# A change to a kernel

A Trainium2 kernel in Tile. Each change is traced through the code before it is run; then its result is given, and at the end why.

## The inputs

From the reference program:

~~~python
D_MODEL = 1024
BATCH = 1
SEQ = 1024
DEPTH = 2
DEC_BATCH = 1
DEC_SEQ = 32
PAST_LEN = 512
CHUNK = 64
Q_BLOCK = 128
N_MIXERS = 2
N_SSD = (DEPTH + 1) // 2
N_SB = DEPTH // 2
SSD_EXPAND = 2
D_INNER = SSD_EXPAND * D_MODEL
SSD_HEADDIM = 64
SSD_HEADS = D_INNER // SSD_HEADDIM
SSD_GROUPS = 8
SSD_HPG = SSD_HEADS // SSD_GROUPS
SSD_STATE = 128
SSD_CONV = 4
CONV_DIM = D_INNER + 2 * SSD_GROUPS * SSD_STATE
D_IN_PROJ = 2 * D_INNER + 2 * SSD_GROUPS * SSD_STATE + SSD_HEADS
SB_HEADS = 16
SB_HEADDIM = D_MODEL // SB_HEADS
SB_SCALE = 1.0 / math.sqrt(SB_HEADDIM)
D_FF = 4 * D_MODEL
EPS = 1e-6
kernel_name = 'hybrid_ssd_stickbreaking_stream_step'
_first_inputs = setup_inputs
_narrow_inputs = setup_inputs
~~~

The reference program's inputs, by name, type and shape:

~~~text
x_prompt: float32 [1, 1024, 1024]
x_sample: float32 [1, 32, 1024]
state_ssm: float32 [1, 1, 32, 64, 128]
state_conv: float32 [1, 1, 3, 4096]
cache_k: float32 [1, 1, 512, 16, 64]
cache_v: float32 [1, 1, 512, 16, 64]
norm_mix: float32 [2, 1024]
norm_mlp: float32 [2, 1024]
ssd_in_w: float32 [1, 1024, 6176]
ssd_conv_w: float32 [1, 4, 4096]
ssd_conv_b: float32 [1, 4096]
ssd_dt_bias: float32 [1, 32]
ssd_a_log: float32 [1, 32]
ssd_d: float32 [1, 32]
ssd_norm_w: float32 [1, 2048]
ssd_out_w: float32 [1, 2048, 1024]
sb_qkv_w: float32 [1, 1024, 3072]
sb_q_gain: float32 [1, 64]
sb_k_gain: float32 [1, 64]
sb_out_w: float32 [1, 1024, 1024]
mlp_up: float32 [2, 1024, 4096]
mlp_down: float32 [2, 4096, 1024]
~~~

## The kernel

This version passes the check below.

~~~python
from contextlib import ExitStack
import concourse.bass as bass
import concourse.tile as tile
from concourse import mybir
from concourse._compat import with_exitstack
F32 = mybir.dt.float32
F32R = mybir.dt.float32r
BF16 = mybir.dt.bfloat16
AF = mybir.ActivationFunctionType
ALU = mybir.AluOpType
PSUM = bass.MemoryType.PSUM
D = 1024
SEQ = 1024
DEC = 32
T = SEQ + DEC
KD = D // 128
NG = 3
GW = T // NG
GRP = [slice(g * GW, (g + 1) * GW) for g in range(NG)]
EPS = 1e-6
PAST = 512
C_ONES = 0
C_BLK = 128
C_ID = 256
C_MASK = 384
C_NMIX = 512
C_NMLP = C_NMIX + 16
C_CW = C_NMLP + 16
C_CB = C_CW + 128
C_SC = C_CB + 32
C_DTB = C_SC + 96
C_AL = C_DTB + 1
C_DS = C_AL + 1
C_NW = C_DS + 16
C_QG = C_NW + 16
C_KG = C_QG + 1
C_HALF = C_KG + 1
NC_COLS = C_HALF + 4
def weave(main, side):
    n, m = len(main), len(side)
    j = 0
    for i, f in enumerate(main):
        f()
        want = (i + 1) * m // n
        while j < want:
            side[j]()
            j += 1
    while j < m:
        side[j]()
        j += 1
@with_exitstack
def hybrid_step(ctx: ExitStack, tc: tile.TileContext, xt, cst, cbf, w_in, w_out, w_up0, w_dn0, w_qkv, w_o,
                w_up1, w_dn1, ssm0, ck, cv, y_o, pssm_o, sssm_o, conv_o, pk_o, v_o):
    nc = tc.nc
    ve, sc, gp, te = nc.vector, nc.scalar, nc.gpsimd, nc.tensor
    dma = nc.sync.dma_start
    cp = ctx.enter_context(tc.tile_pool(name="cp", bufs=1))
    ap = ctx.enter_context(tc.tile_pool(name="ap", bufs=1))
    wp = ctx.enter_context(tc.tile_pool(name="wp", bufs=2))
    hx = ctx.enter_context(tc.tile_pool(name="hx", bufs=1))
    dp = ctx.enter_context(tc.tile_pool(name="dp", bufs=1, space=bass.MemoryType.DRAM))
    cs = cp.tile([128, NC_COLS], F32, name="cs", tag="cs")
    cb16 = cp.tile([128, 320], BF16, name="cb16", tag="cb16")
    ident = cs[:, C_ID:C_ID + 128]
    ones = cs[:, C_ONES:C_ONES + 128]
    blk = cs[:, C_BLK:C_BLK + 128]
    def col(c, n=1):
        return cs[:, c:c + n]
    rstd = ap.tile([128, T], F32, name="rstd", tag="rstd")
    xg = {}
    def load_w(src, name, split=True):
        if isinstance(src, bass.AP):
            st = wp.tile([128, 1024], F32, name=f"ws_{name}", tag="ws", bufs=2)
            dma(st, src)
            if not split:
                return st
        else:
            st = src
        hi = wp.tile([128, 1024], F32R, name=f"wh_{name}", tag="wh", bufs=3)
        lo = wp.tile([128, 1024], F32R, name=f"wl_{name}", tag="wl", bufs=3)
        sc.activation(hi, st, AF.Copy)
        ve.tensor_tensor(lo, st, hi.bitcast(F32), op=ALU.subtract)
        return hi, lo
    def gemm(src, xs, pp, evac, name, f0=0, w=None, tag="g", gmajor=False):
        box = {}
        nk = len(xs)
        def start():
            box["w"] = w() if callable(w) else load_w(src, name)
            box["ps"] = [pp.tile([128, 512], F32, name=f"ps_{name}_{g}", tag=tag) for g in range(NG)]
        def kstep(k):
            if k == 0:
                start()
            wh, wl = box["w"]
            xh, xl = xs[k]
            c = k * (1024 // nk) + f0
            for i, (a, b) in enumerate(((wh, xh), (wh, xl), (wl, xh))):
                for g in range(NG):
                    te.matmul(box["ps"][g][:, :GW], a[:, c:c + 128], b[:, GRP[g]],
                              start=(k == 0 and i == 0), stop=(k == nk - 1 and i == 2))
            if k == nk - 1:
                for g in range(NG):
                    evac(g, box["ps"][g][:, :GW])
        def gstep(g, k0):
            if k0 == 0:
                if g == 0:
                    box["w"] = w() if callable(w) else load_w(src, name)
                box["ps"] = pp.tile([128, 512], F32, name=f"ps_{name}_{g}", tag=tag)
            wh, wl = box["w"]
            for k in range(k0, min(k0 + 4, nk)):
                xh, xl = xs[k]
                c = k * (1024 // nk) + f0
                for i, (a, b) in enumerate(((wh, xh), (wh, xl), (wl, xh))):
                    te.matmul(box["ps"][:, :GW], a[:, c:c + 128], b[:, GRP[g]],
                              start=(k == 0 and i == 0), stop=(k == nk - 1 and i == 2))
            if k0 + 4 >= nk:
                evac(g, box["ps"][:, :GW])
        if gmajor:
            return [lambda g=g, k=k: gstep(g, k) for g in range(NG) for k in range(0, nk, 4)]
        return [lambda k=k: kstep(k) for k in range(nk)]
    def run(thunks):
        for f in thunks:
            f()
    def xsplit(d, x, gain, name):
        h = ap.tile([128, T], F32R, name=f"xh_{name}", tag=f"xh{d}")
        l = ap.tile([128, T], F32R, name=f"xl_{name}", tag=f"xl{d}")
        if gain is None:
            sc.activation(h, x, AF.Copy)
            ve.tensor_tensor(l, x, h.bitcast(F32), op=ALU.subtract)
        else:
            sc.activation(h, x, AF.Copy, scale=gain)
            ve.scalar_tensor_tensor(l, x, gain, h.bitcast(F32), op0=ALU.mult, op1=ALU.subtract)
        xg[d] = (h, l)
    def newton(pss, n, out, m, q):
        for g, ps in enumerate(pss):
            ve.tensor_scalar(m[:, GRP[g]], ps[:, :GW], 1.0 / n, EPS, op0=ALU.mult, op1=ALU.add)
        sc.activation(out, m, AF.Ln)
        sc.activation(out, out, AF.Exp, scale=-0.5)
        sc.activation(q, out, AF.Square)
        ve.scalar_tensor_tensor(q, m, -0.5, q, op0=ALU.mult, op1=ALU.mult)
        ve.scalar_tensor_tensor(out, q, 1.5, out, op0=ALU.add, op1=ALU.mult)
    def colsum(pp, tag, lhs, x, name):
        out = []
        for g in range(NG):
            ps = pp.tile([128, 512], F32, name=f"ss_{name}{g}", tag=tag)
            te.matmul(ps[:, :GW], lhs, x[:, GRP[g]], start=True, stop=True)
            out.append(ps)
        return out
    class Norm:
        def __init__(self, gain_col, tp, name, tag="sq", bufs=2):
            self.tp, self.name, self.gain, self.tag, self.bufs = tp, name, gain_col, tag, bufs
            self.n = 0
        def scratch(self, name):
            return self.tp.tile([128, T], F32, name=f"{name}_{self.name}", tag=self.tag, bufs=self.bufs)
        def add(self, d, x):
            xsplit(d, x, col(self.gain + d), f"{self.name}{d}")
            if self.n == 0:
                sc.activation(rstd, x, AF.Square)
            else:
                s = self.scratch(f"sq{d}")
                sc.activation(s, x, AF.Square)
                (ve if self.n == KD - 1 else gp).tensor_tensor(rstd, rstd, s, op=ALU.add)
            self.n += 1
        def finish(self, pp, tag="g"):
            newton(colsum(pp, tag, ones, rstd, self.name), D, rstd, self.scratch("m"), self.scratch("q"))
    def ssd_layer():
        acs_d = dp.tile([32, T], F32, name="acs_d", tag="acs_d")
        een_d = dp.tile([32, 9], F32, name="een_d", tag="een_d")
        yn_d = dp.tile([16, 128, T], F32, name="yn_d", tag="yn_d")
        st = ExitStack()
        with st:
            sp = st.enter_context(tc.tile_pool(name="sp", bufs=1))
            qp = st.enter_context(tc.tile_pool(name="qp", bufs=2))
            first = ExitStack()
            pg = first.enter_context(tc.tile_pool(name="p0", bufs=8, space=PSUM))
            pa = None
            w48 = load_w(w_in[48], "i48", split=False)
            dma(cs, cst)
            nm = Norm(C_NMIX, qp, "n0", tag="cv")
            for d in range(KD):
                x = hx.tile([128, T], F32, name=f"x0_{d}", tag=f"h{d}")
                dma(x, xt[d])
                nm.add(d, x)
            dma(cb16, cbf)
            nm.finish(pg)
            SW = 288
            dtT = sp.tile([128, 9, 32], F32, name="dtT", tag="dtT")
            ddT = sp.tile([128, 9, 32], F32, name="ddT", tag="ddT")
            naT = sp.tile([128, 9, 32], F32, name="naT", tag="naT")
            een = sp.tile([128, 32, 9], F32, name="een", tag="een")
            def P32(n):
                return qp.tile([128, SW], F32, name=n, tag=n, bufs=1)
            v, dt, u, s, s2, q, acs, rs = (P32(n) for n in ("dtv", "dt", "dtu", "dts", "dts2", "dtq", "acs", "rs"))
            ve.memset(v[:, 256:SW], 0.0)
            def dt_evac(g, ps):
                t0, t1 = g * GW, (g + 1) * GW
                for sg in range(5):
                    lo, hi = max(256 * sg, t0), min(256 * sg + 256, t1, T)
                    if lo < hi:
                        p0, c0 = (32 * sg, lo - 256 * sg) if sg < 4 else (0, lo - 768)
                        ve.tensor_tensor(v[p0:p0 + 32, c0:c0 + hi - lo], ps[96:128, lo - t0:hi - t0],
                                         rstd[96:128, lo:hi], op=ALU.mult)
            def dt_chain():
                na = qp.tile([128, 1], F32, name="na", tag="na", bufs=1)
                sc.activation(na, col(C_AL), AF.Exp)
                sc.activation(v, v, AF.Identity, bias=col(C_DTB))
                sc.activation(u, v, AF.Abs)
                sc.activation(u, u, AF.Exp, scale=-1.0)
                ve.tensor_scalar(s, u, 2.0, None, op0=ALU.add)
                ve.reciprocal(s, s)
                ve.tensor_tensor(s, s, u, op=ALU.mult)
                sc.activation(s2, s, AF.Square)
                ve.tensor_scalar(q, s2, 2.0 / 17, 2.0 / 15, op0=ALU.mult, op1=ALU.add)
                for c in (13, 11, 9, 7, 5, 3, 1):
                    ve.tensor_tensor(q, q, s2, op=ALU.mult)
                    ve.tensor_scalar(q, q, 2.0 / c, None, op0=ALU.add)
                ve.tensor_tensor(q, q, s, op=ALU.mult)
                ve.scalar_tensor_tensor(dt, v, 0.0, q, op0=ALU.max, op1=ALU.add)
                ve.tensor_scalar(u, dt, na[:, 0:1], -1.0, op0=ALU.mult, op1=ALU.mult)
                gp.memset(rs, 1.0)
                for c in range(3):
                    gp.memset(rs[:, 128 * c:128 * c + 1], 0.0)
                ve.tensor_tensor_scan(acs, rs, u, 0.0, op0=ALU.mult, op1=ALU.add)
                ee = qp.tile([128, 3], F32, name="ee", tag="ee", bufs=1)
                for c in range(3):
                    n = 128 if c < 2 else 32
                    cc = slice(128 * c, 128 * c + n)
                    last = acs[:, 128 * c + n - 1:128 * c + n]
                    sc.activation(ee[:, c:c + 1], last, AF.Exp)
                    ve.tensor_scalar(s[:, cc], acs[:, cc], last, -1.0, op0=ALU.subtract, op1=ALU.mult)
                for sg in range(4):
                    r = slice(32 * sg, 32 * sg + 32)
                    dma(acs_d[:, 256 * sg:256 * sg + 256], acs[r, 0:256])
                    dma(een_d[:, 2 * sg:2 * sg + 2], ee[r, 0:2])
                dma(acs_d[:, SEQ:], acs[0:32, 256:SW])
                dma(een_d[:, 8:9], ee[0:32, 2:3])
                dma(een, een_d.partition_broadcast(128))
                sc.activation(s, s, AF.Exp)
                ve.tensor_tensor(s, s, dt, op=ALU.mult)
            def dt_tokens():
                for src, dst, scl, n in ((dt, dtT, 1.0, "dt"), (s, ddT, 1.0, "dd"), (acs, naT, -1.0, "na")):
                    ps = pg.tile([128, 512], F32, name=f"tp_{n}", tag="g")
                    for c in range(2):
                        te.transpose(ps[:, 128 * c:128 * c + 128], src[:, 128 * c:128 * c + 128], ident)
                    te.transpose(ps[0:32, 256:288], src[0:32, 256:SW], ident[0:32, 0:32])
                    sc.activation(dst[:, 0:8, :].rearrange("p (s c) h -> p c s h", c=2),
                                  ps[:, 0:256].rearrange("p (c s h) -> p c s h", c=2, h=32), AF.Copy, scale=scl)
                    sc.activation(dst[0:32, 8, :], ps[0:32, 256:288], AF.Copy, scale=scl)
            cwh = sp.tile([128, 160], F32, name="cwh", tag="cwh")
            sc.activation(cwh, cs[:, C_CW:C_CW + 160], AF.Copy, scale=0.5)
            pre = [sp.tile([128, T + 6], F32, name=f"pre{i}", tag=f"pre{i}") for i in range(2)]
            for p in pre:
                ve.memset(p[:, 0:3], 0.0)
            cvo = sp.tile([128, 32, 6], F32, name="cvo", tag="cvo")
            slots = {}
            cnt = [0]
            def conv_tile(g, kind):
                ct = {"x0": 2 * g, "x1": 2 * g + 1, "B": 16 + g, "C": 24 + g}[kind]
                slot = {"B": 0, "C": 1, "x0": 2, "x1": 3}[kind]
                fi = 6 * g + slot
                p = pre[cnt[0] % 2]
                cnt[0] += 1
                def evac(gi, ps):
                    lo, hi = gi * GW, (gi + 1) * GW
                    if hi <= SEQ:
                        ve.tensor_tensor(p[:, 3 + lo:3 + hi], ps, rstd[:, GRP[gi]], op=ALU.mult)
                    else:
                        n = SEQ - lo
                        ve.tensor_tensor(p[:, 3 + lo:3 + SEQ], ps[:, :n], rstd[:, lo:SEQ], op=ALU.mult)
                        ve.tensor_tensor(p[:, 6 + SEQ:], ps[:, n:], rstd[:, SEQ:], op=ALU.mult)
                        post()
                def post():
                    gp.tensor_copy(p[:, 3 + SEQ:6 + SEQ], cs[:, C_SC + 3 * ct:C_SC + 3 * ct + 3])
                    gp.tensor_copy(cvo[:, ct, 0:3], p[:, SEQ:SEQ + 3])
                    gp.tensor_copy(cvo[:, ct, 3:6], p[:, T + 3:T + 6])
                    n = SEQ + 3 + DEC
                    a = qp.tile([128, T + 6], F32, name=f"cv_{g}{kind}", tag="cv", bufs=2)
                    w = [cwh[:, 4 * ct + i:4 * ct + i + 1] for i in range(4)]
                    ve.tensor_scalar(a[:, :n], p[:, 0:n], w[0], cwh[:, 128 + ct:129 + ct], op0=ALU.mult, op1=ALU.add)
                    for i in (1, 2):
                        ve.scalar_tensor_tensor(a[:, :n], p[:, i:i + n], w[i], a[:, :n], op0=ALU.mult, op1=ALU.add)
                    o = hx.tile([128, T], F32, name=f"s_{g}{kind}", tag=f"h{4 * (g % 2) + slot}")
                    ve.scalar_tensor_tensor(o[:, :SEQ], p[:, 3:3 + SEQ], w[3], a[:, :SEQ], op0=ALU.mult, op1=ALU.add)
                    ve.scalar_tensor_tensor(o[:, SEQ:], p[:, 6 + SEQ:], w[3], a[:, SEQ + 3:n], op0=ALU.mult, op1=ALU.add)
                    sc.activation(a[:, :T], o, AF.Tanh)
                    ve.scalar_tensor_tensor(o, a[:, :T], 1.0, o, op0=ALU.add, op1=ALU.mult)
                    slots[g, kind] = o
                return gemm(w_in[fi], [xg[k] for k in range(KD)], pg, evac, f"i{fi}", gmajor=pa is not None)
            def z_tile(g, j):
                fi = 6 * g + 4 + j
                box = {}
                def slot():
                    if g == 7:
                        return hx.tile([128, T], F32, name=f"z_{g}{j}", tag=f"h{j}")
                    return qp.tile([128, T], F32, name=f"z_{g}{j}", tag=f"z{j}", bufs=1)
                def evac(gi, ps):
                    if gi == 0:
                        box["z"] = slot()
                    z = box["z"]
                    ve.scalar_tensor_tensor(z[:, GRP[gi]], ps, 0.5, rstd[:, GRP[gi]], op0=ALU.mult, op1=ALU.mult)
                    if gi == NG - 1:
                        t = qp.tile([128, T + 6], F32, name=f"zt_{g}{j}", tag="cv", bufs=2)
                        sc.activation(t[:, :T], z, AF.Tanh)
                        ve.scalar_tensor_tensor(z, t[:, :T], 1.0, z, op0=ALU.add, op1=ALU.mult)
                        slots[g, f"z{j}"] = z
                return gemm(w_in[fi], [xg[k] for k in range(KD)], pg, evac, f"i{fi}", gmajor=True)
            def scan_thunks(g):
                out = []
                box = {}
                def stage_a(c):
                    w = 128 if c < 8 else 32
                    tk = slice(128 * c, 128 * c + w)
                    B, C, x0, x1 = (slots[g, k] for k in ("B", "C", "x0", "x1"))
                    ab = qp.tile([128, 4, 128], F32, name=f"ab_{g}_{c}", tag="ab", bufs=3)
                    dma(ab[:, :, :w], acs_d[4 * g:4 * g + 4, tk].partition_broadcast(128))
                    A = pa.tile([128, 512], F32, name=f"pa_{g}_{c}", tag="pa", bufs=2)
                    te.matmul(A[0:w, 0:w], B[:, tk], C[:, tk], start=True, stop=True)
                    te.transpose(A[0:w, 128:256], x0[:, tk], ident)
                    te.transpose(A[0:w, 256:384], x1[:, tk], ident)
                    te.transpose(A[0:w, 384:512], B[:, tk], ident)
                    cbm = qp.tile([128, 128], F32, name=f"cbm_{g}_{c}", tag="cbm")
                    ve.tensor_tensor(cbm[0:w, :w], A[0:w, 0:w], cs[0:w, C_MASK:C_MASK + w], op=ALU.mult)
                    L = qp.tile([128, 4, 128], F32, name=f"L_{g}_{c}", tag="L")
                    for h in range(4):
                        gp.tensor_scalar(L[0:w, h, :w], ab[0:w, h, :w], naT[0:w, c, 4 * g + h:4 * g + h + 1], 0.0,
                                         op0=ALU.add, op1=ALU.min)
                    sc.activation(L[0:w, :, :w], L[0:w, :, :w], AF.Exp)
                    ve.tensor_tensor(L[0:w, :, :w], L[0:w, :, :w], cbm[0:w, None, :w].to_broadcast([w, 4, w]), op=ALU.mult)
                    xd = qp.tile([128, 2, 256], F32, name=f"xd_{g}_{c}", tag="xd")
                    xv = A[0:w, 128:384].rearrange("p (h d) -> p h d", d=64)
                    for i, src in enumerate((dtT, ddT)):
                        ve.tensor_tensor(xd[0:w, i, :].rearrange("p (h d) -> p h d", d=64), xv,
                                         src[0:w, c, 4 * g:4 * g + 4, None].to_broadcast([w, 4, 64]), op=ALU.mult)
                    bt = qp.tile([128, 128], F32, name=f"bt_{g}_{c}", tag="bt")
                    sc.activation(bt[0:w, :], A[0:w, 384:512], AF.Copy)
                    if c > 0:
                        sc.activation(ab[:, :, :w], ab[:, :, :w], AF.Exp)
                        gp.tensor_tensor(ab[:, :, :w], ab[:, :, :w],
                                         C[:, None, tk].to_broadcast([128, 4, w]), op=ALU.mult)
                    box[c] = (L, xd, bt, ab)
                def stage_b(c):
                    w = 128 if c < 8 else 32
                    tk = slice(128 * c, 128 * c + w)
                    L, xd, bt, ce = box.pop(c)
                    if c == 8:
                        h = qp.tile([128, 256], F32, name=f"h0_{g}", tag="hst", bufs=3)
                        dma(h, ssm0[g])
                    elif c == 0:
                        h = None
                    else:
                        h = box["h"]
                    Bp = pa.tile([128, 512], F32, name=f"pb_{g}_{c}", tag="pb", bufs=2)
                    te.matmul(Bp[:, 256:512], bt[0:w, :], xd[0:w, 1, :], start=True, stop=True)
                    for hd in range(4):
                        o = Bp[64 * (hd % 2):64 * (hd % 2) + 64, 128 * (hd // 2):128 * (hd // 2) + w]
                        te.matmul(o, xd[0:w, 0, 64 * hd:64 * hd + 64], L[0:w, hd, :w], start=True, stop=(h is None))
                        if h is not None:
                            te.matmul(o, h[:, 64 * hd:64 * hd + 64], ce[:, hd, :w], start=False, stop=True)
                    hn = qp.tile([128, 256], F32, name=f"h_{g}_{c}", tag="hst", bufs=3)
                    if h is None:
                        ve.tensor_copy(hn, Bp[:, 256:512])
                    else:
                        ht = qp.tile([128, 256], F32, name=f"ht_{g}_{c}", tag="ht", bufs=1)
                        gp.tensor_tensor(ht.rearrange("p (h d) -> p h d", d=64), h.rearrange("p (h d) -> p h d", d=64),
                                         een[:, 4 * g:4 * g + 4, c, None].to_broadcast([128, 4, 64]), op=ALU.mult)
                        ve.tensor_tensor(hn, ht, Bp[:, 256:512], op=ALU.add)
                    for j in range(2):
                        x = slots[g, f"x{j}"]
                        ve.scalar_tensor_tensor(x[:, tk], x[:, tk], col(C_DS + 2 * g + j), Bp[:, 128 * j:128 * j + w],
                                                op0=ALU.mult, op1=ALU.add)
                    box["h"] = hn
                    if c == 7:
                        dma(pssm_o[g], hn)
                    if c == 8:
                        dma(sssm_o[g], hn)
                for c in range(9):
                    out.append(lambda c=c: stage_a(c))
                    if c > 0:
                        out.append(lambda c=c: stage_b(c - 1))
                out.append(lambda: stage_b(8))
                return out
            def gate(g):
                ys = [slots[g, f"x{j}"] for j in range(2)]
                box = {}
                def scratch(n):
                    return qp.tile([128, T + 6], F32, name=f"{n}_{g}", tag="cv", bufs=2)[:, :T]
                def a():
                    box["s"] = [scratch(f"gs{j}") for j in range(2)]
                    for j in range(2):
                        gp.tensor_tensor(ys[j], ys[j], slots[g, f"z{j}"], op=ALU.mult)
                        sc.activation(box["s"][j], ys[j], AF.Square)
                    gp.tensor_tensor(box["s"][0], box["s"][0], box["s"][1], op=ALU.add)
                def b():
                    m = qp.tile([128, T], F32, name=f"gm_{g}", tag="gm", bufs=1)
                    newton(colsum(pa, "pb", ones, box["s"][0], f"g{g}"), 256, box["s"][1], m, box["s"][0])
                def c():
                    for j in range(2):
                        ve.scalar_tensor_tensor(ys[j], ys[j], col(C_NW + 2 * g + j), box["s"][1],
                                                op0=ALU.mult, op1=ALU.mult)
                        dma(yn_d[2 * g + j], ys[j])
                return [a, b, c]
            run(gemm(w48, [xg[k] for k in range(KD)], pg, dt_evac, "dt"))
            run(conv_tile(0, "B"))
            run(conv_tile(0, "C"))
            dt_chain()
            run(conv_tile(0, "x0"))
            run(conv_tile(0, "x1"))
            dt_tokens()
            first.close()
            pg = st.enter_context(tc.tile_pool(name="pg", bufs=4, space=PSUM, reuse_waits="tile"))
            pa = st.enter_context(tc.tile_pool(name="pa", bufs=2, space=PSUM, reuse_waits="tile"))
            for g in range(8):
                main, side = [], scan_thunks(g)
                if g > 0:
                    main += z_tile(g - 1, 0) + z_tile(g - 1, 1) + gate(g - 1)
                if g < 7:
                    for k in ("B", "C", "x0", "x1"):
                        main += conv_tile(g + 1, k)
                else:
                    main += z_tile(7, 0) + z_tile(7, 1)
                weave(main, side)
            dma(conv_o, cvo)
            run(gate(7))
        return yn_d
    def mlp_pools(st, name):
        mp = st.enter_context(tc.tile_pool(name=f"mp{name}", bufs=2, reuse_waits="tile"))
        pp = st.enter_context(tc.tile_pool(name=f"pp{name}", bufs=8, space=PSUM, reuse_waits="tile"))
        return mp, pp
    def accum(X, d):
        def f(g, ps):
            ve.tensor_tensor(X[d][:, GRP[g]], X[d][:, GRP[g]], ps, op=ALU.add)
        return f
    def down_block(src, xs, X, pp, name, done=None, gmajor=False):
        out = []
        box = {}
        def weights(dpair, j):
            if j == 0:
                box["w"] = load_w(src[dpair], f"{name}_{dpair}")
            return box["w"]
        for dpair in range(4):
            for j in range(2):
                d = 2 * dpair + j
                out += gemm(None, xs, pp, accum(X, d), f"{name}_{d}", f0=128 * j,
                            w=lambda dpair=dpair, j=j: weights(dpair, j), gmajor=gmajor)
                if done:
                    out.append(lambda d=d: done(d))
        return out
    def mlp(X, w_up, w_dn, mp, pp, name, done):
        mids = {}
        def up(f):
            def evac(g, ps):
                if g == 0:
                    mids[f] = (mp.tile([128, T], F32R, name=f"mh_{name}{f}", tag="mh", bufs=6),
                               mp.tile([128, T], F32R, name=f"ml_{name}{f}", tag="ml", bufs=6))
                h, l = mids[f]
                v = mp.tile([128, GW], F32, name=f"v_{name}{f}{g}", tag="v", bufs=3)
                ve.scalar_tensor_tensor(v, ps, 0.0, rstd[:, GRP[g]], op0=ALU.max, op1=ALU.mult)
                sc.activation(h[:, GRP[g]], v, AF.Square)
                gp.tensor_tensor(v, v, v, op=ALU.mult)
                ve.tensor_tensor(l[:, GRP[g]], v, h[:, GRP[g]].bitcast(F32), op=ALU.subtract)
            run(gemm(w_up[f], [xg[k] for k in range(KD)], pp, evac, f"u{name}{f}"))
        for f in range(6):
            up(f)
        for b in range(8):
            run(down_block(w_dn[b], [mids[4 * b + i] for i in range(4)], X, pp, f"d{name}{b}",
                           done if b == 7 else None))
            for f in range(4 * b + 6, min(4 * b + 10, 32)):
                up(f)
    def attention(o_d, x_d, aa):
        at = aa.enter_context(tc.tile_pool(name="at", bufs=2, reuse_waits="tile"))
        pg = aa.enter_context(tc.tile_pool(name="atg", bufs=2, space=PSUM, reuse_waits="tile"))
        pz = aa.enter_context(tc.tile_pool(name="atz", bufs=3, space=PSUM, reuse_waits="tile"))
        pw = aa.enter_context(tc.tile_pool(name="atw", bufs=2, space=PSUM, reuse_waits="tile"))
        po = aa.enter_context(tc.tile_pool(name="ato", bufs=1, space=PSUM, reuse_waits="tile"))
        xs = [xg[k] for k in range(KD)]
        data = {}
        def project(hp, j):
            box = {}
            nm = f"{'qkv'[j]}{hp}"
            def evac(g, ps):
                if g == 0:
                    box["r"] = at.tile([128, T], F32, name=f"raw_{nm}", tag="raw", bufs=3)
                ve.tensor_tensor(box["r"][:, GRP[g]], ps, rstd[:, GRP[g]], op=ALU.mult)
                if g == NG - 1:
                    (finish_v if j == 2 else finish_qk)()
            def finish_v():
                r = box["r"]
                dma(v_o[hp], r)
                V = at.tile([128, 9, 128], F32, name=f"V_{hp}", tag="V", bufs=2)
                for c0, n in ((0, 4), (4, 4), (8, 1)):
                    ps = pw.tile([128, 4, 128], F32, name=f"vt_{hp}{c0}", tag="w")
                    w = 32 if c0 == 8 else 128
                    for c in range(c0, c0 + n):
                        te.transpose(ps[0:w, c - c0, :], r[:, 128 * c:128 * c + w], ident)
                    sc.activation(V[0:w, c0:c0 + n, :], ps[0:w, :n, :], AF.Copy)
                data[hp, "V"] = V
            def finish_qk():
                r = box["r"]
                sq = at.tile([128, T], F32, name=f"sq_{nm}", tag="p", bufs=2)
                m = at.tile([128, T], F32, name=f"hm_{nm}", tag="hm", bufs=1)
                rs = at.tile([128, T], F32, name=f"rs_{nm}", tag="rs", bufs=1)
                sc.activation(sq, r, AF.Square)
                newton(colsum(pw, "w", blk, sq, nm), 64, rs, m, sq)
                ve.scalar_tensor_tensor(r, r, col(C_QG if j == 0 else C_KG), rs, op0=ALU.mult, op1=ALU.mult)
                h = hx.tile([128, SEQ], F32R, name=f"h_{nm}", tag=f"h{4 * (hp % 2) + 2 * j}")
                l = hx.tile([128, SEQ], F32R, name=f"l_{nm}", tag=f"h{4 * (hp % 2) + 2 * j + 1}")
                sc.activation(h, r[:, :SEQ], AF.Copy)
                ve.tensor_tensor(l, r[:, :SEQ], h.bitcast(F32), op=ALU.subtract)
                data[hp, j] = (h, l)
                if j == 1:
                    dma(pk_o[hp], r)
                    ks = at.tile([128, DEC], F32, name=f"ks_{hp}", tag="ks", bufs=2)
                    ve.tensor_copy(ks, r[:, SEQ:])
                    data[hp, "ks"] = ks
                else:
                    qs = at.tile([128, 2 * DEC], F32, name=f"qs_{hp}", tag="qs", bufs=2)
                    gp.memset(qs, 0.0)
                    ve.tensor_copy(qs[0:64, 0:DEC], r[0:64, SEQ:])
                    ve.tensor_copy(qs[64:128, DEC:], r[64:128, SEQ:])
                    data[hp, "qs"] = qs
            return gemm(w_qkv[3 * hp + j], xs, pg, evac, nm, gmajor=True)
        def attend(hp):
            box = {}
            def stick(z, W, np_, nm):
                p = at.tile([128, T], F32, name=f"p_{nm}", tag="p", bufs=2)
                b = at.tile([128, T], F32, name=f"b_{nm}", tag="b", bufs=2)
                c = 0
                for ps, w in z:
                    sc.activation(p[0:np_, c:c + w], ps[0:np_, :w], AF.Sigmoid, scale=-0.125)
                    sc.activation(b[0:np_, c:c + w], ps[0:np_, :w], AF.Sigmoid, scale=0.125)
                    c += w
                ve.tensor_tensor_scan(p[0:np_, 1:W][:, ::-1], p[0:np_, 1:W][:, ::-1], p[0:np_, 1:W][:, ::-1], 1.0,
                                      op0=ALU.mult, op1=ALU.bypass)
                gp.tensor_tensor(b[0:np_, 0:W - 1], b[0:np_, 0:W - 1], p[0:np_, 1:W], op=ALU.mult)
                return b
            def stage_a(i, h):
                (qh, ql), (kh, kl) = data[hp, 0], data[hp, 1]
                W = 128 * (i + 1)
                nz = 1 if W <= 512 else 2
                n = W // nz
                r = slice(64 * h, 64 * h + 64)
                qb = slice(128 * i, 128 * i + 128)
                zs = []
                for pc in range(nz):
                    z = pz.tile([128, 512], F32, name=f"z_{hp}{i}{h}{pc}", tag="z")
                    nn = max(n, 256)
                    kc = slice(pc * n, pc * n + nn)
                    for t, (a, b) in enumerate(((qh, kh), (qh, kl), (ql, kh))):
                        te.matmul(z[:, :nn], a[r, qb], b[r, kc], start=(t == 0), stop=(t == 2 and pc < nz - 1))
                    if pc == nz - 1:
                        te.matmul(z[:, n - 128:n], cb16[:, 0:128], cb16[:, 128:256], start=False, stop=True)
                    zs.append((z, n))
                box[i, h] = stick(zs, W, 128, f"{hp}{i}{h}")
            def stage_b(i, h):
                b = box.pop((i, h))
                V = data[hp, "V"]
                if h == 0:
                    box["o"] = po.tile([128, 512], F32, name=f"o_{hp}{i}", tag="o")
                o = box["o"]
                for c0 in range(0, i + 1, 4):
                    n = min(4, i + 1 - c0)
                    ps = pw.tile([128, 4, 128], F32, name=f"wt_{hp}{i}{h}{c0}", tag="w")
                    for c in range(n):
                        te.transpose(ps[:, c, :], b[:, 128 * (c0 + c):128 * (c0 + c) + 128], ident)
                    wt = at.tile([128, 4, 128], F32, name=f"wts_{hp}{i}{h}{c0}", tag="wt", bufs=3)
                    if c0 == 0:
                        sc.activation(wt[:, :n, :], ps[:, :n, :], AF.Copy)
                    else:
                        ve.tensor_copy(wt[:, :n, :], ps[:, :n, :])
                    for c in range(n):
                        te.matmul(o[64 * h:64 * h + 64, :128], V[:, c0 + c, 64 * h:64 * h + 64], wt[:, c, :],
                                  start=(c0 + c == 0), stop=(c0 + c == i))
                if h == 1:
                    sc.activation(data[hp, "O"][:, 128 * i:128 * i + 128], o[:, :128], AF.Copy)
            def sample_a():
                data[hp, "O"] = at.tile([128, T], F32, name=f"O_{hp}", tag="O", bufs=1)
                k = at.tile([128, PAST], F32, name=f"ck_{hp}", tag="ck", bufs=1)
                dma(k, ck[hp])
                c = at.tile([128, 4, 128], F32, name=f"cv_{hp}", tag="cvs", bufs=1)
                dma(c, cv[hp])
                box["cv"] = c
                z0 = pz.tile([128, 512], F32, name=f"zs_{hp}", tag="z")
                z1 = pz.tile([128, 512], F32, name=f"zt_{hp}", tag="z")
                qs = data[hp, "qs"]
                te.matmul(z0[0:64, :PAST], qs, k, start=True, stop=True)
                te.matmul(z1[0:64, :DEC], qs, data[hp, "ks"], start=True, stop=False)
                te.matmul(z1[0:64, :DEC], cb16[:, 0:64], cb16[:, 256:288], start=False, stop=True)
                box["s"] = stick([(z0, PAST), (z1, DEC)], PAST + DEC, 64, f"s{hp}")
            def sample_b():
                b = box.pop("s")
                ps = pw.tile([128, 8, 64], F32, name=f"wt_s{hp}", tag="w")
                for c in range(5):
                    w = 128 if c < 4 else DEC
                    te.transpose(ps[0:w, c, :], b[0:64, 128 * c:128 * c + w], ident[0:64, 0:64])
                wt = at.tile([128, 5, 64], F32, name=f"wts_s{hp}", tag="wt", bufs=3)
                sc.activation(wt[:, 0:4, :], ps[:, 0:4, :], AF.Copy)
                sc.activation(wt[0:DEC, 4, :], ps[0:DEC, 4, :], AF.Copy)
                o = po.tile([128, 512], F32, name=f"o_s{hp}", tag="o")
                for c in range(4):
                    te.matmul(o[:, :64], box["cv"][:, c, :], wt[:, c, :], start=(c == 0), stop=False)
                te.matmul(o[:, :64], data[hp, "V"][0:DEC, 8, :], wt[0:DEC, 4, :], start=False, stop=True)
                O = data[hp, "O"]
                for h in range(2):
                    r = slice(64 * h, 64 * h + 64)
                    sc.activation(O[r, SEQ:], o[r, DEC * h:DEC * h + DEC], AF.Copy)
            units = [(sample_a, sample_b)]
            for i in range(8):
                for h in range(2):
                    units.append((lambda i=i, h=h: stage_a(i, h), lambda i=i, h=h: stage_b(i, h)))
            out = []
            for n, (a, _) in enumerate(units):
                out.append(a)
                if n:
                    out.append(units[n - 1][1])
            out.append(units[-1][1])
            out.append(lambda: dma(o_d[hp], data[hp, "O"]))
            return out
        for j in range(3):
            run(project(0, j))
        for hp in range(7):
            weave(project(hp + 1, 0) + project(hp + 1, 1) + project(hp + 1, 2), attend(hp))
        X = load_x(x_d, range(8))
        weave(down_block(w_o[0], load_o(o_d, 0, at, "raw", 3), X, pg, "p0", gmajor=True), attend(7))
        return X
    def load_x(src, order):
        X = [hx.tile([128, T], F32, name=f"X_{src.tensor.name}{d}", tag=f"h{order[d]}") for d in range(KD)]
        for d in range(KD):
            dma(X[d], src[d])
        return X
    def load_o(src, b, tp, tag, bufs=2, mids=False):
        xs = []
        for i in range(4):
            y = tp.tile([128, T], F32, name=f"yl_{tp.name}{b}{i}", tag=tag, bufs=bufs)
            dma(y, src[4 * b + i])
            if mids:
                xs.append((tp.tile([128, T], F32R, name=f"yh_{tp.name}{b}{i}", tag="mh", bufs=6),
                           tp.tile([128, T], F32R, name=f"yo_{tp.name}{b}{i}", tag="ml", bufs=6)))
                sc.activation(xs[i][0], y, AF.Copy)
                ve.tensor_tensor(xs[i][1], y, xs[i][0].bitcast(F32), op=ALU.subtract)
            else:
                xsplit(4 * (b % 2) + i, y, None, f"y{b}{i}")
                xs.append(xg[4 * (b % 2) + i])
        return xs
    yn_d = ssd_layer()
    x_d = dp.tile([KD, 128, T], F32, name="x_d", tag="x_d")
    o_d = dp.tile([KD, 128, T], F32, name="o_d", tag="o_d")
    with ExitStack() as st:
        mp, pp = mlp_pools(st, "a")
        X = load_x(xt, (2, 3, 4, 5, 0, 1, 6, 7))
        nm = Norm(C_NMLP, mp, "n1")
        nm2 = Norm(C_NMIX + 8, mp, "n2")
        for b in range(4):
            run(down_block(w_out[b], load_o(yn_d, b, mp, "sq", mids=b == 3), X, pp, f"o{b}",
                           (lambda d: nm.add(d, X[d])) if b == 3 else None))
        nm.finish(pp)
        def done(d):
            dma(x_d[d], X[d])
            nm2.add(d, X[d])
        mlp(X, w_up0, w_dn0, mp, pp, "a", done)
        nm2.finish(pp)
    with ExitStack() as st:
        X = attention(o_d, x_d, st)
    with ExitStack() as st:
        mp, pp = mlp_pools(st, "b")
        nm = Norm(C_NMLP + 8, mp, "n3")
        run(down_block(w_o[1], load_o(o_d, 1, mp, "sq", mids=True), X, pp, "p1", lambda d: nm.add(d, X[d])))
        nm.finish(pp)
        mlp(X, w_up1, w_dn1, mp, pp, "b", lambda d: dma(y_o[d], X[d]))
def _layout(i):
    import ml_dtypes
    import numpy as np
    def tiles(w, kt, fw):
        k, f = w.shape
        a = w.reshape(k // (128 * kt), kt, 128, f // fw, fw).transpose(0, 3, 2, 1, 4)
        return np.ascontiguousarray(a.reshape(k // (128 * kt), f // fw, 128, kt * fw))
    def cols(v):
        return v.reshape(-1, 128).T
    a = {}
    x = np.concatenate([i["x_prompt"][0], i["x_sample"][0]], axis=0)
    a["xt"] = np.ascontiguousarray(x.T).reshape(KD, 128, T)
    c = np.zeros((128, NC_COLS), np.float32)
    r = np.arange(128)
    c[:, C_ONES:C_ONES + 128] = 1.0
    c[:, C_BLK:C_BLK + 128] = (r[:, None] // 64 == r[None] // 64)
    c[:, C_ID:C_ID + 128] = np.eye(128)
    c[:, C_MASK:C_MASK + 128] = r[None] >= r[:, None]
    c[:, C_NMIX:C_NMIX + 16] = cols(i["norm_mix"])
    c[:, C_NMLP:C_NMLP + 16] = cols(i["norm_mlp"])
    c[:, C_CW:C_CW + 128] = i["ssd_conv_w"][0].reshape(4, 32, 128).transpose(2, 1, 0).reshape(128, 128)
    c[:, C_CB:C_CB + 32] = cols(i["ssd_conv_b"])
    c[:, C_SC:C_SC + 96] = i["state_conv"][0, 0].reshape(3, 32, 128).transpose(2, 1, 0).reshape(128, 96)
    c[:, C_DTB] = np.tile(i["ssd_dt_bias"][0], 4)
    c[:, C_AL] = np.tile(i["ssd_a_log"][0], 4)
    c[:, C_DS:C_DS + 16] = cols(np.repeat(i["ssd_d"][0], 64))
    c[:, C_NW:C_NW + 16] = cols(i["ssd_norm_w"])
    c[:, C_QG] = np.tile(i["sb_q_gain"][0], 2)
    c[:, C_KG] = np.tile(i["sb_k_gain"][0], 2)
    a["cst"] = c
    b = np.zeros((128, 320), np.float32)
    b[:, 0:128] = np.eye(128)
    b[:, 128:256] = np.where(r[None] >= r[:, None], -1e30, 0.0)
    b[:64, 256:288] = np.where(r[None, :32] >= r[:64, None] % 32, -1e30, 0.0)
    a["cbf"] = b.astype(ml_dtypes.bfloat16)
    w = i["ssd_in_w"][0]
    f = []
    for g in range(8):
        for s in (4096 + 128 * g, 5120 + 128 * g, 2048 + 256 * g, 2176 + 256 * g, 256 * g, 256 * g + 128):
            f.append(w[:, s:s + 128])
    f.append(w[:, 6048:6176])
    a["w_in"] = tiles(np.concatenate(f, axis=1), 8, 128)[0]
    a["w_out"] = tiles(i["ssd_out_w"][0], 4, 256)
    qkv = i["sb_qkv_w"][0].reshape(D, 3, 8, 128).transpose(0, 2, 1, 3).reshape(D, 3 * D)
    a["w_qkv"] = tiles(qkv, 8, 128)[0]
    a["w_o"] = tiles(i["sb_out_w"][0], 4, 256)
    for l in range(2):
        a[f"w_up{l}"] = tiles(i["mlp_up"][l], 8, 128)[0]
        a[f"w_dn{l}"] = tiles(i["mlp_down"][l], 4, 256)
    a["ssm0"] = np.ascontiguousarray(i["state_ssm"][0, 0].reshape(8, 256, 128).transpose(0, 2, 1))
    a["ck"] = np.ascontiguousarray(i["cache_k"][0, 0].reshape(PAST, D).T).reshape(8, 128, PAST)
    a["cv"] = np.ascontiguousarray(i["cache_v"][0, 0].reshape(4, 128, 8, 128).transpose(2, 1, 0, 3))
    return a
_INS = ["xt", "cst", "cbf", "w_in", "w_out", "w_up0", "w_dn0", "w_qkv", "w_o", "w_up1", "w_dn1", "ssm0", "ck", "cv"]
_OUTS = {"y": (KD, 128, T), "pssm": (8, 128, 256), "sssm": (8, 128, 256), "conv": (128, 32, 6),
         "pk": (8, 128, T), "v": (8, 128, T)}
def kernel(**inputs):
    import numpy as np
    import concourse.bacc as bacc
    from concourse.bass_utils import run_bass_kernel_spmd
    nc = bacc.Bacc("TRN2", target_bir_lowering=False, num_devices=1)
    lay = _layout({k: np.asarray(v) for k, v in inputs.items()})
    arrays, args = {}, []
    for n in _INS:
        arrays[f"in_{n}"] = lay[n]
        args.append(nc.dram_tensor(f"in_{n}", lay[n].shape, mybir.dt.from_np(lay[n].dtype), kind="ExternalInput").ap())
    for n, s in _OUTS.items():
        args.append(nc.dram_tensor(f"out_{n}", s, F32, kind="ExternalOutput").ap())
    with tile.TileContext(nc) as tc:
        hybrid_step(tc, *args)
    r = run_bass_kernel_spmd(nc, [arrays], core_ids=[0]).results[0]
    return _unlay({n: np.asarray(r[f"out_{n}"]) for n in _OUTS})
def _unlay(o):
    import numpy as np
    c = np.ascontiguousarray
    def tokens(a):
        return a.reshape(D, T).T
    y, k, v = tokens(o["y"]), tokens(o["pk"]), tokens(o["v"])
    conv = o["conv"].transpose(2, 1, 0).reshape(6, 4096)
    ps, ss = (c(o[n].transpose(0, 2, 1)).reshape(1, 1, 32, 64, 128) for n in ("pssm", "sssm"))
    heads = (1, 1, -1, 16, 64)
    return (c(y[None, :SEQ]), c(y[None, SEQ:]), ps, c(conv[None, None, 0:3]),
            c(k[:SEQ]).reshape(heads), c(v[:SEQ]).reshape(heads), ss, c(conv[None, None, 3:6]),
            c(k[SEQ:]).reshape(heads), c(v[SEQ:]).reshape(heads))
~~~

## The check

Each version is built for the chip and then run in the instruction-level simulator with its race detector on. The run must end, and the outputs must be finite and agree with the reference within bounds. A version can fail by a data race, a semaphore race, a deadlock, NaN or inf, wrong values, a read of memory that it has not written, or a refusal by the build. The simulator fills memory that was never written with NaN and refuses most reads of bytes that still belong to an earlier tile. Tile gives a tile its slot at its first write; tiles of one tag take their slots in the order in which the code first writes them, while other ready work may be reordered; a deadlock over slots is found when the kernel is built. The race detector takes semaphore waits and drains, with what follows from them, as order. Queue order serves between TensorE's matmuls and transposes, except in the row-tile case below; on another engine it does not order a compute instruction's write after an earlier compute instruction's read, whatever the distance. It also counts as data races, when nothing orders them, two engines on one PSUM bank and 32-partition quadrant, reads included; two matmuls from different row tiles of one tiling mode into one bank and quadrant; and two Pool instructions in which different Q7 cores both read or both write the same 16 partitions, the cores being counted from each operand's start partition. A wait on an engine's compute instruction covers its earlier compute instructions. Most reads of SBUF or PSUM bytes last written under another tensor's name are refused, padding included.

## Change 1, to the kernel above

~~~diff
--- before.py
+++ after.py
@@ -48,6 +48,14 @@
     while j < m:
         side[j]()
         j += 1
+def late(make, n):
+    box = []
+    def go(i):
+        if i == 0:
+            box.extend(make())
+            assert len(box) == n, len(box)
+        box[i]()
+    return [lambda i=i: go(i) for i in range(n)]
 @with_exitstack
 def hybrid_step(ctx: ExitStack, tc: tile.TileContext, xt, cst, cbf, w_in, w_out, w_up0, w_dn0, w_qkv, w_o,
                 w_up1, w_dn1, ssm0, ck, cv, y_o, pssm_o, sssm_o, conv_o, pk_o, v_o):
@@ -81,7 +89,7 @@
         sc.activation(hi, st, AF.Copy)
         ve.tensor_tensor(lo, st, hi.bitcast(F32), op=ALU.subtract)
         return hi, lo
-    def gemm(src, xs, pp, evac, name, f0=0, w=None, tag="g", gmajor=False):
+    def gemm(src, xs, pp, evac, name, f0=0, w=None, tag="g", gmajor=False, mid=None):
         box = {}
         nk = len(xs)
         def start():
@@ -98,6 +106,8 @@
                     te.matmul(box["ps"][g][:, :GW], a[:, c:c + 128], b[:, GRP[g]],
                               start=(k == 0 and i == 0), stop=(k == nk - 1 and i == 2))
             if k == nk - 1:
+                if mid:
+                    mid()
                 for g in range(NG):
                     evac(g, box["ps"][g][:, :GW])
         def gstep(g, k0):
@@ -151,14 +161,15 @@
             self.n = 0
         def scratch(self, name):
             return self.tp.tile([128, T], F32, name=f"{name}_{self.name}", tag=self.tag, bufs=self.bufs)
-        def add(self, d, x):
+        def add(self, d, x, sq=None, add=None):
             xsplit(d, x, col(self.gain + d), f"{self.name}{d}")
-            if self.n == 0:
-                sc.activation(rstd, x, AF.Square)
+            s = self.scratch(f"sq{d}") if self.n else rstd
+            if sq is gp:
+                gp.tensor_tensor(s, x, x, op=ALU.mult)
             else:
-                s = self.scratch(f"sq{d}")
                 sc.activation(s, x, AF.Square)
-                (ve if self.n == KD - 1 else gp).tensor_tensor(rstd, rstd, s, op=ALU.add)
+            if self.n:
+                (add or (ve if self.n == KD - 1 else gp)).tensor_tensor(rstd, rstd, s, op=ALU.add)
             self.n += 1
         def finish(self, pp, tag="g"):
             newton(colsum(pp, tag, ones, rstd, self.name), D, rstd, self.scratch("m"), self.scratch("q"))
@@ -173,15 +184,18 @@
             first = ExitStack()
             pg = first.enter_context(tc.tile_pool(name="p0", bufs=8, space=PSUM))
             pa = None
-            w48 = load_w(w_in[48], "i48", split=False)
-            dma(cs, cst)
+            pre = [sp.tile([128, T + 6], F32, name=f"pre{i}", tag=f"pre{i}") for i in range(2)]
+            for p in pre:
+                ve.memset(p[:, 0:3], 0.0)
+            w48 = load_w(w_in[48], "i48")
             nm = Norm(C_NMIX, qp, "n0", tag="cv")
             for d in range(KD):
                 x = hx.tile([128, T], F32, name=f"x0_{d}", tag=f"h{d}")
                 dma(x, xt[d])
-                nm.add(d, x)
+                if d == 0:
+                    dma(cs, cst)
+                nm.add(d, x, gp if d % 2 else sc, ve)
             dma(cb16, cbf)
-            nm.finish(pg)
             SW = 288
             dtT = sp.tile([128, 9, 32], F32, name="dtT", tag="dtT")
             ddT = sp.tile([128, 9, 32], F32, name="ddT", tag="ddT")
@@ -247,9 +261,6 @@
                     sc.activation(dst[0:32, 8, :], ps[0:32, 256:288], AF.Copy, scale=scl)
             cwh = sp.tile([128, 160], F32, name="cwh", tag="cwh")
             sc.activation(cwh, cs[:, C_CW:C_CW + 160], AF.Copy, scale=0.5)
-            pre = [sp.tile([128, T + 6], F32, name=f"pre{i}", tag=f"pre{i}") for i in range(2)]
-            for p in pre:
-                ve.memset(p[:, 0:3], 0.0)
             cvo = sp.tile([128, 32, 6], F32, name="cvo", tag="cvo")
             slots = {}
             cnt = [0]
@@ -275,7 +286,7 @@
                     n = SEQ + 3 + DEC
                     a = qp.tile([128, T + 6], F32, name=f"cv_{g}{kind}", tag="cv", bufs=2)
                     w = [cwh[:, 4 * ct + i:4 * ct + i + 1] for i in range(4)]
-                    ve.tensor_scalar(a[:, :n], p[:, 0:n], w[0], cwh[:, 128 + ct:129 + ct], op0=ALU.mult, op1=ALU.add)
+                    gp.tensor_scalar(a[:, :n], p[:, 0:n], w[0], cwh[:, 128 + ct:129 + ct], op0=ALU.mult, op1=ALU.add)
                     for i in (1, 2):
                         ve.scalar_tensor_tensor(a[:, :n], p[:, i:i + n], w[i], a[:, :n], op0=ALU.mult, op1=ALU.add)
                     o = hx.tile([128, T], F32, name=f"s_{g}{kind}", tag=f"h{4 * (g % 2) + slot}")
@@ -321,7 +332,7 @@
                     ve.tensor_tensor(cbm[0:w, :w], A[0:w, 0:w], cs[0:w, C_MASK:C_MASK + w], op=ALU.mult)
                     L = qp.tile([128, 4, 128], F32, name=f"L_{g}_{c}", tag="L")
                     for h in range(4):
-                        gp.tensor_scalar(L[0:w, h, :w], ab[0:w, h, :w], naT[0:w, c, 4 * g + h:4 * g + h + 1], 0.0,
+                        ve.tensor_scalar(L[0:w, h, :w], ab[0:w, h, :w], naT[0:w, c, 4 * g + h:4 * g + h + 1], 0.0,
                                          op0=ALU.add, op1=ALU.min)
                     sc.activation(L[0:w, :, :w], L[0:w, :, :w], AF.Exp)
                     ve.tensor_tensor(L[0:w, :, :w], L[0:w, :, :w], cbm[0:w, None, :w].to_broadcast([w, 4, w]), op=ALU.mult)
@@ -398,7 +409,7 @@
                                                 op0=ALU.mult, op1=ALU.mult)
                         dma(yn_d[2 * g + j], ys[j])
                 return [a, b, c]
-            run(gemm(w48, [xg[k] for k in range(KD)], pg, dt_evac, "dt"))
+            run(gemm(None, [xg[k] for k in range(KD)], pg, dt_evac, "dt", w=lambda: w48, mid=lambda: nm.finish(pg)))
             run(conv_tile(0, "B"))
             run(conv_tile(0, "C"))
             dt_chain()
@@ -410,17 +421,21 @@
             pa = st.enter_context(tc.tile_pool(name="pa", bufs=2, space=PSUM, reuse_waits="tile"))
             for g in range(8):
                 main, side = [], scan_thunks(g)
+                gt = gate(g - 1) if g > 0 else []
                 if g > 0:
-                    main += z_tile(g - 1, 0) + z_tile(g - 1, 1) + gate(g - 1)
+                    main += z_tile(g - 1, 0) + z_tile(g - 1, 1)
                 if g < 7:
                     for k in ("B", "C", "x0", "x1"):
-                        main += conv_tile(g + 1, k)
+                        main += gt[0:1] + conv_tile(g + 1, k)
+                        gt = gt[1:]
                 else:
-                    main += z_tile(7, 0) + z_tile(7, 1)
+                    main += gt[0:1] + z_tile(7, 0) + gt[1:2] + z_tile(7, 1) + gt[2:3]
+                    side += [lambda: dma(conv_o, cvo)] + gate(7)
+                    X = load_x(xt, (2, 3, 4, 5, 0, 1, 6, 7))
+                    main += late(lambda: down_block(w_out[0], load_o(yn_d, 0, sp, lambda i: f"pre{i % 2}", 1), X, pg,
+                                                    "o0", gmajor=True), 24)
                 weave(main, side)
-            dma(conv_o, cvo)
-            run(gate(7))
-        return yn_d
+        return yn_d, X
     def mlp_pools(st, name):
         mp = st.enter_context(tc.tile_pool(name=f"mp{name}", bufs=2, reuse_waits="tile"))
         pp = st.enter_context(tc.tile_pool(name=f"pp{name}", bufs=8, space=PSUM, reuse_waits="tile"))
@@ -629,7 +644,7 @@
     def load_o(src, b, tp, tag, bufs=2, mids=False):
         xs = []
         for i in range(4):
-            y = tp.tile([128, T], F32, name=f"yl_{tp.name}{b}{i}", tag=tag, bufs=bufs)
+            y = tp.tile([128, T], F32, name=f"yl_{tp.name}{b}{i}", tag=tag(i) if callable(tag) else tag, bufs=bufs)
             dma(y, src[4 * b + i])
             if mids:
                 xs.append((tp.tile([128, T], F32R, name=f"yh_{tp.name}{b}{i}", tag="mh", bufs=6),
@@ -640,15 +655,14 @@
                 xsplit(4 * (b % 2) + i, y, None, f"y{b}{i}")
                 xs.append(xg[4 * (b % 2) + i])
         return xs
-    yn_d = ssd_layer()
+    yn_d, X = ssd_layer()
     x_d = dp.tile([KD, 128, T], F32, name="x_d", tag="x_d")
     o_d = dp.tile([KD, 128, T], F32, name="o_d", tag="o_d")
     with ExitStack() as st:
         mp, pp = mlp_pools(st, "a")
-        X = load_x(xt, (2, 3, 4, 5, 0, 1, 6, 7))
         nm = Norm(C_NMLP, mp, "n1")
         nm2 = Norm(C_NMIX + 8, mp, "n2")
-        for b in range(4):
+        for b in range(1, 4):
             run(down_block(w_out[b], load_o(yn_d, b, mp, "sq", mids=b == 3), X, pp, f"o{b}",
                            (lambda d: nm.add(d, X[d])) if b == 3 else None))
         nm.finish(pp)
~~~

### Trace

1. The hunks, in order.
 - `late` adds a helper that builds a thunk list at its first call.
 - `gemm` gains `mid`, called before the evacuations of the last k step.
 - `Norm.add` gains a squaring engine and an adding engine; it touches `rstd` and tag `cv` scratch.
 - The SSD prologue moves `pre` up, splits `w48` early, loads `cs` after the first x tile, and drops `nm.finish(pg)`.
 - `post` moves its first `tensor_scalar` to Pool, and `stage_a` moves the L clamp to Vector.
 - The dt gemm takes `w=lambda: w48` and `mid` runs `nm.finish`.
 - The group loop spreads `gate` over the convs. At g = 7 it calls `load_x` (tags h2, h3, h4, h5, h0, h1, h6, h7), puts `gate(7)` in the side list, and adds the 24 thunks of `o0`.
 - `load_o` accepts a callable tag. The later section drops its `load_x` and starts at b = 1.

2. `late`: does 24 match? `down_block` makes 4 × 2 gemms. Each has nk = 4 and `gmajor`, so `range(0, 4, 4)` gives one thunk for each of 3 groups: 24, with no `done`. The assertion holds.

3. `Norm.add`: is everything written before use? For n = 0, `s` is `rstd`, and d = 0 passes `sc`, so `sc.activation(s, x, AF.Square)` fills it. For d = 1, `gp.tensor_tensor(s, x, x, op=ALU.mult)` writes a `cv` tile and `ve` adds it. Operands are SBUF fp32, legal for Pool. The gain column is read after `dma(cs, cst)`, issued at d = 0 before `nm.add`. Later callers pass neither argument and keep the old behaviour.

4. The dt gemm with `mid`: can PSUM run short? `p0` has 8 buffers; the gemm holds 3 and `colsum` takes 3 more. `nm.finish(pg)` runs before `evac`, so `dt_evac` reads a finished `rstd`. `w48` is the (hi, lo) pair and `callable(w)` returns it; `wh` and `wl` have 3 buffers each. This is sound.

5. `pre` moved: the columns 0 to 2 are still memset before any conv writes column 3 onward, and the conv reads `p[:, 0:n]` under the same names. Columns 3+SEQ to 5+SEQ are filled by the `gp.tensor_copy` in `post`.

6. Pool `tensor_scalar` in `post` reads SBUF `p` and two [128,1] columns of `cwh`, all SBUF. The clamp now on Vector reads `ab` and `naT`, also SBUF. No PSUM operand reaches Pool. Tile places the waits between engines.

7. The spread gate for 0 < g < 7: does `cv` (bufs = 2) lock? Part a writes gs0 and gs1, taking both slots. Conv B's `a` tile then needs gs0 back, whose last use is in part b, written after conv B. Part b needs only gs0, gs1, `gm` and `pb`, none of which depends on conv B, so it is ready work that can go first. Conv C's tile then needs the slot of conv B's tile or that of gs1, last read by part c, which depends only on b. Part c also comes before conv x0, which reuses its `ys` tag (for g = 1, `s_2x0` has tag h2, as has `s_0x0`). No cycle forms here.

8. g = 7, Python order. main is 12 (z of 6) + 1 + 6 + 1 + 6 + 1 + 24 = 51 thunks; side is 18 scan thunks + 1 + 3 = 22. `gate(7)` part a is side index 19, run once (i+1)·22//51 ≥ 20, so i+1 = 47. `slots[7, "z1"]` is set by main thunk 26 (counted from 1). No key is missing.

9. `load_o` at `o0` puts `yl` tiles in `pre0`/`pre1`, whose earlier tiles are last used by conv_tile(7, ·) in the g = 6 pass. It reads yn_d[0..3], written by gates 0 and 1. xh0 to xh3 are rewritten after z_71 has been written out, and the z gemms hold their old handles. This closes.

10. `load_x` at g = 7: which tags does it take, and what still needs them? `X = load_x(xt, (2, 3, 4, 5, 0, 1, 6, 7))` is a direct call, not a thunk. Its `dma(X[d], src[d])` lines are therefore written before `weave(main, side)` runs. In `hx`, bufs = 1, tag by tag:
 - h2, h3 hold x0, x1 of group 6, last read by gate(6), which is in main. X[0], X[1] wait for that gate, which needs nothing of X.
 - h4 to h7 hold B, C, x0, x1 of group 7. X[2], X[3] wait for scan 7; X[6], X[7] wait for scan 7 and gate 7.
 - h0, h1 held B and C of group 6, last read in scan 6. X[4] and X[5] take these.

11. Does anyone else still want h0 and h1? `z_tile` was not altered: `if g == 7: return hx.tile([128, T], F32, name=f"z_{g}{j}", tag=f"h{j}")`. Its `slot()` is called in `evac` at gi == 0, inside the weave. The first write of z_70 thus comes after the DMA into X[4], both with tag h0; likewise z_71 after X[5] on h1. In the earlier kernel `load_x` ran after `ssd_layer` returned, so z_7 came first.

12. Can X[4] be released before z_70 is written? X[4] is accumulated by o0, then by w_out blocks b = 1, 2, 3, read by `nm.add`, accumulated through all of `mlp`, and stored by `dma(x_d[d], X[d])`. Block b = 3 loads yn_d[12..15]. yn_d[14] and yn_d[15] are written only by gate(7) part c, after part a reads `slots[7, f"z{j}"]`. So z_70 waits for X[4]'s release, that waits for block 3, that for gate(7), and that for z_70.

13. Could reordering save it? Tiles of one tag are first written in code order, so z_70 cannot take h0 before X[4]. There is one slot, and no other tag is offered. The cycle is closed on every schedule, for h0 and again for h1.

14. Ranking: steps 2 to 9 leave no fault. The slot cycle of steps 10 to 13 is certain and stands on printed lines. It should appear while the kernel is built, before any instruction is simulated: a deadlock over slots.

Verdict before the run: it deadlocks (chance of passing: 3 in 100).

### Result

The version deadlocked.

~~~text
DeadlockException: Deadlock detected!
Tile X_in_xt6_7108 (needed by I-7116, InstDMACopy from kernel.py::642) is waiting for a slot of tag 'h6' of pool 'hx' (bufs=1); all of that tag's slots are held by s_7x0_6925.
Tile yl_sp02_7718 (needed by I-7719, InstDMACopy from kernel.py::648) is waiting for a slot of tag 'pre0' of pool 'sp' (bufs=1); all of that tag's slots are held by yl_sp00_7706.
Tile xh_y00_7708 (needed by I-7710, InstActivation from kernel.py::137) is waiting for a slot of tag 'xh0' of pool 'ap' (bufs=1); all of that tag's slots are held by xh_n00_97.
Tile X_in_xt7_7109 (needed by I-7117, InstDMACopy from kernel.py::642) is waiting for a slot of tag 'h7' of pool 'hx' (bufs=1); all of that tag's slots are held by s_7x1_7078.
Tile yl_sp03_7724 (needed by I-7725, InstDMACopy from kernel.py::648) is waiting for a slot of tag 'pre1' of pool 'sp' (bufs=1); all of that tag's slots are held by yl_sp01_7712.
Tile xh_y01_7714 (needed by I-7716, InstActivation from kernel.py::137) is waiting for a slot of tag 'xh1' of pool 'ap' (bufs=1); all of that tag's slots are held by xh_n01_104.
Tile z_70_7448 (needed by I-7449, InstTensorScalarPtr from kernel.py::310) is waiting for a slot of tag 'h0' of pool 'hx' (bufs=1); all of that tag's slots are held by X_in_xt4_7106.
Tile wh_o0_2_8013 (needed by I-8015, InstActivation from kernel.py::89) is waiting for a slot of tag 'wh' of pool 'wp' (bufs=3); all of that tag's slots are held by wh_i47_7561, wh_o0_0_7732, wh_o0_1_7884.
Tile ws_o1_0_8290 (needed by I-8291, InstDMACopy from kernel.py::82) is waiting for a slot of tag 'ws' of pool 'wp' (bufs=2); all of that tag's slots are held by ws_o0_2_8011, ws_o0_3_8138.
Tile ps_i47_1_7608 (needed by I-7609, InstMatmult from kernel.py::123) is waiting for a slot of tag 'g' of pool 'pg' (bufs=4); all of that tag's slots are held by ps_i46_0_7400, ps_i46_1_7450, ps_i46_2_7492, ps_i47_0_7565.
[cut]
~~~

## Trying a fix

Step 12 found this cycle. In the message, z_70_7448, first written by I-7449, waits for h0 of hx (bufs=1), held by X_in_xt4_7106, which is X[4]. No visible line shows its twin z_71 on h1, and the list is cut.

~~~diff
--- before.py
+++ after.py
@@ -301,6 +301,4 @@
                 box = {}
                 def slot():
-                    if g == 7:
-                        return hx.tile([128, T], F32, name=f"z_{g}{j}", tag=f"h{j}")
                     return qp.tile([128, T], F32, name=f"z_{g}{j}", tag=f"z{j}", bufs=1)
                 def evac(gi, ps):
~~~

Group 7 now takes tags z0 and z1 of qp, which z_60 and z_61 free after gate(6) part a. That part is written before z_tile(7, 0) and needs nothing of X, so h0 and h1 belong to X[4] and X[5] alone. No pool grows. X[6] and X[7] still wait for gate(7), which needs no output of o0. The remaining risk is a fault in the untested prologue or tail. Chance of passing: 83 in 100.

The patched version passed the check.

The pass confirms that z_70 and z_71 leave the slot circle once they use `z0` and `z1`; it does not prove any hunk of the change alone, and the patched version was not run on a chip. The patch cures the fault. What it gives up is that group 7's z tiles now wait for `gate(6)` part a. Another place to mend is the `load_x` call, deferred until after both z tiles; X[4] and X[5] would then wait for `gate(7)` part a.

## Why change 1 failed

Tiles of one tag are first written in code order, and a one-slot tag passes on only when its holder's last use is done; so a holder must not need its successor. The rule is Tile's, applied while instructions are ordered. Before the change, `load_x` ran after `ssd_layer()` had returned, so group 7's z tiles took `h0` and `h1` first and the residual tiles followed.

On a chip. The build stops while the instructions are being ordered, so no program exists and nothing reaches a chip.

The trace in hindsight. Steps 10 and 11 decided it, and steps 12 and 13 close the circle. Step 12 takes the long way round, through block 3. The message also shows a shorter circle, through PSUM. `ps_i47_1` waits for tag `g`, whose four slots are held by `ps_i46_0` to `ps_i46_2`, which cannot be evacuated without z_70, and by `ps_i47_0`. The `g` tiles of `o0` come after `ps_i47_1` in code order, and X[4] cannot be released before `o0` has accumulated into it. The patched version keeps the edits that steps 2 to 9 cleared, so the doubts raised there are settled as far as the check goes.

To carry over. When a load into a one-slot tag is moved ahead of deferred thunks, list which of those thunks first write a tile of the same tag, and ask whether the loaded tile's last use needs their result. With several slots in the tag, ask it of all the tiles that hold them. A call made while a thunk list is being built writes its instructions before all thunks in that list.
